# A change to a kernel

A Trainium2 kernel in Tile. Each change is traced through the code before it is run; then its result is given, and at the end why.

## The inputs

From the reference program:

~~~python
D_MODEL = 1024
BATCH = 1
SEQ = 1024
DEPTH = 2
DEC_BATCH = 8
DEC_SEQ = 4
PAST_LEN = 2048
PAGE_SIZE = 128
N_AB_LAYERS = (DEPTH + 1) // 2
N_C_LAYERS = DEPTH // 2
MIX_WIDTH = D_MODEL
POOL_WIDTH = MIX_WIDTH // 2
POOL_WINDOWS = (2, 4, 8, 16)
POOL_GROUP = POOL_WIDTH // len(POOL_WINDOWS)
POOL_STATE = max(POOL_WINDOWS) - 1
SSM_WIDTH = MIX_WIDTH - POOL_WIDTH
SSM_GROUP = 16
SSM_GROUPS = SSM_WIDTH // SSM_GROUP
SSM_STATE = 64
SSM_CHUNK = 128
ATT_HEADS = 16
HEAD_DIM = 64
ATT_WIDTH = ATT_HEADS * HEAD_DIM
DILATED_PATTERNS = ((128, 1), (512, 4), (2048, 16))
MAX_WINDOW = max(w for w, _ in DILATED_PATTERNS)
ATT_BLOCK = 128
FFN_HIDDEN = -(-(8 * D_MODEL) // (3 * 256)) * 256
RMS_EPS = 1e-6
kernel_name = 'hybrid_pool_s5_dilated_attn_step'
~~~

The reference program's inputs, by name, type and shape:

~~~text
x_prompt: float32 [1, 1024, 1024]
x_sample: float32 [8, 4, 1024]
state_pool: float32 [1, 8, 15, 512]
state_s5: float32 [1, 8, 32, 64, 2]
cache_k: float32 [1, 8, 2048, 16, 64]
cache_v: float32 [1, 8, 2048, 16, 64]
norm_gains: float32 [2, 4, 1024]
ab_w_in: float32 [1, 1024, 1024]
ab_pool_w: float32 [1, 4, 128, 128]
ab_pool_scale: float32 [1, 512]
ab_lambda_re: float32 [1, 32, 64]
ab_lambda_im: float32 [1, 32, 64]
ab_log_dt: float32 [1, 32]
ab_b_re: float32 [1, 32, 64, 16]
ab_b_im: float32 [1, 32, 64, 16]
ab_c_re: float32 [1, 32, 16, 64]
ab_c_im: float32 [1, 32, 16, 64]
ab_d: float32 [1, 512]
ab_w_glu: float32 [1, 512, 512]
ab_b_glu: float32 [1, 512]
ab_w_out: float32 [1, 1024, 1024]
c_w_qkv: float32 [1, 1024, 3072]
c_w_o: float32 [1, 1024, 1024]
ffn_w_gate: float32 [2, 1024, 2816]
ffn_w_up: float32 [2, 1024, 2816]
ffn_w_down: float32 [2, 2816, 1024]
~~~

## The kernel

This version passes the check below. Parts that the changes do not touch are left out, as marked.

~~~python
import math
from contextlib import ExitStack
import concourse.bass as bass
import concourse.tile as tile
from concourse import mybir
from concourse.masks import make_identity
from concourse._compat import with_exitstack
F32 = mybir.dt.float32
BF16 = mybir.dt.bfloat16
F32R = mybir.dt.float32r
AF = mybir.ActivationFunctionType
ALU = mybir.AluOpType
# ... lines 13 to 15 left out
ORDER = ("inputs rotate out outputs turn states turn_u scan sums".split(),
         "inputs rotate mix0 mix1 outputs turn scan mix2 means split".split())
PLAIN_V = (1, 5)
PLAIN_U = 3
P = 128
DM = 1024
KT = 8
SEQ = 1024
NB = 8
TS = 4
NT = SEQ + NB * TS
# ... lines 27 to 29 left out
HALF = NT // 2
HID = 2816
HT = HID // P
L = 8
NG = 32
EPS = 1e-6
POOLW = (2, 4, 8, 16)
PI2_A = 6.28125
PI2_B = 0.0019350051879882812
PI2_C = 3.01991598196e-07
MAGIC = 12582912.0
PIF = 3.1415925
NEG = -3.0e38
def dram_ap(base, offset, pattern):
    return bass.AP(tensor=base.tensor, offset=base.offset + offset, ap=[list(x) for x in pattern])
@with_exitstack
def step_kernel(ctx, tc, x_prompt, x_sample, state_pool, state_s5, cache_k, cache_v, norm_gains,
                w_in, pool_w, pool_scale, lambda_re, lambda_im, log_dt, b_re, b_im, c_re, c_im,
                d_skip, w_glu, b_glu, w_out, w_qkv, w_o, w_gate, w_up, w_down, mask_strip,
                y_prompt, y_sample, pool_prompt, s5_prompt, k_prompt, v_prompt, pool_sample,
                s5_sample, k_sample, v_sample, taps=None):
    nc = tc.nc
    taps = taps or {}
    V, A, G, T = nc.vector, nc.scalar, nc.gpsimd, nc.tensor
    mult, add, sub = ALU.mult, ALU.add, ALU.subtract
    class Scope:
# ... lines 56 to 58 left out
        def close(self):
            self.cm.__exit__(None, None, None)
    const = ctx.enter_context(tc.tile_pool(name="const", bufs=1))
    wpool = ctx.enter_context(tc.tile_pool(name="wpool", bufs=3))
    dram = ctx.enter_context(tc.tile_pool(name="dram", bufs=1, space=DRAM))
    uid = [0]
    banks = []
    class Banks:
        def __init__(self, name, mm=4, tp=2, tq=0):
            self.mm, self.tp, self.tq = mm, tp, tq
            self.kinds, self.turn = "", -1
            self.cm = tc.tile_pool(name=name, bufs=1, space=PSUM, reuse_waits="tile")
            self.pool = self.cm.__enter__()
            banks.append(self)
        def close(self):
            assert banks.pop() is self
            self.cm.__exit__(None, None, None)
    def nm(s):
        uid[0] += 1
        return f"{s}_{uid[0]}"
    def mmbank():
        return banks[-1].pool.tile([P, 512], F32, name=nm("mm"), tag="mm", bufs=banks[-1].mm)
    def linbank():
        b = banks[-1]
        if not b.kinds:
            return mmbank()
        b.turn += 1
        return dict(m=mmbank, p=tpbank, q=tqbank)[b.kinds[b.turn % len(b.kinds)]]()[:, 0:512]
    def tpbank():
        return banks[-1].pool.tile([P, 1024], F32, name=nm("tp"), tag="tp", bufs=banks[-1].tp)
    def tqbank():
        if not banks[-1].tq:
            return tpbank()
        return banks[-1].pool.tile([P, 1024], F32, name=nm("tq"), tag="tq", bufs=banks[-1].tq)
    Banks("psum0")
# ... lines 94 to 105 left out
        return wpool.tile([P, 1024], F32, name=nm("wraw"), tag="wraw", bufs=2)
    def wsplit(raw, a=KT, rows=P, lo_eng=G):
# ... lines 108 to 110 left out
        lo_eng.tensor_tensor(lo[:rows], raw[:rows], hi[:rows].bitcast(F32), op=sub)
        return (hi.rearrange("p (a b) -> p a b", a=a), lo.rearrange("p (a b) -> p a b", a=a))
    def weights(src, a=KT, rows=P, dma=nc.sync, lo_eng=G):
        raw = wraw()
        if callable(src):
            src(raw)
        else:
            dma.dma_start(raw.rearrange("p (a b) -> p a b", a=a), src)
        return wsplit(raw, a, rows, lo_eng)
    def psub(o, a, b):
        G.tensor_tensor(o, a, b, op=sub)
    def pcopy(o, a):
        G.tensor_copy(o, a)
    def wcols(w, ncols, c0, n=P):
        return dram_ap(w, c0, [[ncols, P], [P * ncols, KT], [1, n]])
    def split(hi, lo, src, scale=None):
        if scale is None:
            A.copy(hi, src)
            V.tensor_tensor(lo, src, hi.bitcast(F32), op=sub)
        else:
            A.activation(hi, src, AF.Copy, scale=scale)
            V.scalar_tensor_tensor(lo, src, scale, hi.bitcast(F32), op0=mult, op1=sub)
# ... lines 133 to 136 left out
    def lin_first(ws, x, consumes):
        for nt in NTILES:
            for w, c in zip(ws, consumes):
# ... lines 140 to 151 left out
    norm_scope = []
    def open_norms(name, side="left", hb=2):
        norm_scope.append(Scope(name, side))
        norm_scope[-1].hb = hb
    def norm():
        return norm_scope[-1].pool
# ... lines 158 to 166 left out
    def prenorm(i, h, gain, x):
        rows = P if i < 8 else NB * TS
        r = rstd_of(h[:rows], rows)
        xs = norm().tile([P, DM], F32, name=nm("xs"), tag="xs", bufs=norm_scope[-1].hb - 1)
# ... lines 171 to 175 left out
        split(x[0][:, :, c], x[1][:, :, c], pt[:, :, :rows])
    class Whole:
        def __init__(self, x):
            self.x = x
        def first(self, i, pt, state):
            c = slice(i * P, i * P + pt.shape[-1])
            split(self.x[0][:, :, c], self.x[1][:, :, c], pt)
        def second(self, i, state):
            pass
        def third(self, i, state):
            pass
    class Blocks:
        def __init__(self, xp, Y):
            self.xp, self.blk, self.made = xp, {}, {}
            self.homes = {0: (((Y.pool, "q0"), ("B11", "B21")), ((Y.pool, "q2"), ("T1", "T2")),
                              ((xp, "xc"), ("B22", "T3")), ((xp, "xd"), ("T4",))),
                          1: (((Y.pool, "q1"), ("B11", "B21")), ((Y.pool, "q3"), ("T1", "T2")),
                              ((xp, "xa"), ("T3",)), ((xp, "xb"), ("B22",)), ((xp, "xe"), ("T4",)))}
# ... lines 194 to 226 left out
        def first(self, i, pt, state):
# ... lines 228 to 233 left out
                t = self.xp.tile([P, 4, 4, c.stop - c.start], F32, name=nm("tmp"), tag="tmp", bufs=1)
# ... lines 235 to 242 left out
    class Boundary:
# ... lines 244 to 276 left out
        def first(self):
# ... lines 278 to 343 left out
    def xtiles(name, side):
        sc = Scope(name, side)
        sc.x = tuple(sc.pool.tile([P, KT, NT], F32R, name=name + e) for e in "hl")
# ... lines 347 to 426 left out
    ang, are, tmp, tmp2, k = ptile("ang"), ptile("are"), ptile("tmp"), ptile("tmp2"), ptile("kk")
# ... lines 428 to 430 left out
    V.tensor_scalar(k, k, MAGIC, None, op0=sub)
# ... lines 432 to 438 left out
    A.activation(tmp, red, AF.Sin, scale=0.5)
# ... lines 440 to 444 left out
    A.activation(r8, are, AF.Exp, scale=8.0)
    lp_re, lp_im = ptile("lpre", NG * 9), ptile("lpim", NG * 9)
    lpr, lpi = lp_re.rearrange("p (k g) -> p k g", k=9), lp_im.rearrange("p (k g) -> p k g", k=9)
    def cmul(orr, oi, ar, ai, br, bi, eng=V, t=None):
        t1, t2 = t or (tmp, tmp2)
        tt(t1, ai, bi, mult, eng)
# ... lines 451 to 453 left out
        tt(orr, orr, t1, sub, eng)
        tt(oi, oi, t2, add, eng)
# ... lines 456 to 464 left out
    rvr, rvi = (ptile(n, NG * L).rearrange("p (k g) -> p k g", k=L) for n in ("rvr", "rvi"))
    for j in range(L):
        V.tensor_copy(rvr[:, j], lpr[:, L - 1 - j])
        V.tensor_copy(rvi[:, j], lpi[:, L - 1 - j])
# ... lines 469 to 477 left out
    V.tensor_scalar(nr, lpr[:, 1], 1.0, None, op0=sub)
    tt(den, lre, lre, mult)
    tt(tmp, lim, lim, mult)
    tt(den, den, tmp, add)
    V.reciprocal(den, den)
    tt(fr, nr, lre, mult)
    tt(tmp, lpi[:, 1], lim, mult)
    tt(fr, fr, tmp, add)
    tt(fr, fr, den, mult)
    tt(fi, lpi[:, 1], lre, mult)
    tt(tmp, nr, lim, mult)
    tt(fi, fi, tmp, sub)
    tt(fi, fi, den, mult)
    fis = ptile("fis")
    V.tensor_scalar(fis, fi, sgn, None, op0=mult)
# ... lines 493 to 497 left out
    tt(bst, bst, bt, sub)
    tt(g16(bss), g16(bsw), bc(fr), mult)
    tt(g16(bt), g16(braw), bc(fis), mult)
    tt(bss, bss, bt, add)
# ... lines 502 to 513 left out
    lin_first([weights(wcols(w_in, DM, m * P), lo_eng=V) for m in order[:4]], x0, [consume[m] for m in order[:4]])
    h0, h0s = small("h0", 256), small("h0s", 256)
    rawri = qtile("wt", 8 * 144)
# ... lines 517 to 529 left out
    for q in range(4):
        wq = weights(wcols(w_in, DM, order[4 + q] * P), lo_eng=V)
# ... lines 532 to 536 left out
        g4 = lambda t: t.rearrange("p (g s i) -> p g s i", g=8, s=L)
        tt(g4(vp), v3k(bst, L), pw(rvr, 0, L), mult)
        tt(g4(vt), v3k(bss, L), pw(rvi, 0, L), mult)
        V.scalar_tensor_tensor(vp, vt, sgn, vp, op0=mult, op1=sub)
# ... lines 541 to 548 left out
        w, ws, wt = qtile("w", 8 * 144), qtile("ws", 1024, tag="big0"), qtile("wt", 8 * 144)
        w4, wt4 = (t.rearrange("p (g k i) -> p g k i", g=8, k=9) for t in (w, wt))
        tt(w4, v3k(c1, 9), pw(lpr, 0, 9), mult)
        tt(wt4, v3k(c2, 9), pw(lpi, 0, 9), mult)
        tt(w, w, wt, sub)
        nc.sync.dma_start(tabs["w"][q], w)
        wt8 = g4(qtile("wt8", 1024, tag="big1"))
        tt(g4(ws), v3k(c2, L), pw(lpr, 1, 9), mult)
        tt(wt8, v3k(c1, L), pw(lpi, 1, 9), mult)
        V.scalar_tensor_tensor(g4(ws), g4(ws), -1.0, wt8, op0=mult, op1=sub)
        nc.sync.dma_start(tabs["ws"][q], ws)
        for hf in range(2):
# ... lines 561 to 569 left out
            for g in range(4):
                gi = q * 8 + hf * 4 + g
                V.scalar_tensor_tensor(kt3[0:16, g, P:P + 16], idn16, dT[0:16, gi:gi + 1],
                                       kt3[0:16, g, P:P + 16], op0=mult, op1=add)
# ... lines 574 to 578 left out
        G.memset(ec3[:, :, 0:1], 1.0)
        G.memset(es3[:, :, 0:1], 0.0)
        steps = [(j, 0, 1 << j) for j in range(6)] + [(6, 0, 32), (6, 32, 32)]
        for j, c0, n in steps:
            pr = phr[:, j, gs].unsqueeze(2).to_broadcast([P, 8, n])
            pi = phi[:, j, gs].unsqueeze(2).to_broadcast([P, 8, n])
            t1 = e1[:, :8 * n].rearrange("p (g c) -> p g c", g=8)
            t2 = e2[:, :8 * n].rearrange("p (g c) -> p g c", g=8)
            d0 = (1 << j) + c0
            cmul(ec3[:, :, d0:d0 + n], es3[:, :, d0:d0 + n], ec3[:, :, c0:c0 + n], es3[:, :, c0:c0 + n], pr, pi,
                 eng=G, t=(t1, t2))
# ... lines 590 to 592 left out
    tabS.close()
    prepS.close()
    x0S.close()
    yS = YTiles("y0", "left")
    plS = Scope("pool", "right")
    plp = plS.pool
    nc.sync.dma_start(dram_ap(pool_sample, 0, [[15 * 512, NB], [512, 11], [1, 512]]),
                      dram_ap(state_pool, 4 * 512, [[15 * 512, NB], [512, 11], [1, 512]]))
    class Pool:
        def __init__(self, g):
            self.g, self.win = g, POOLW[g]
            self.up = u_all[:, g, :SEQ].rearrange("p (s c) -> p s c", s=L)
            self.un = u_all[:, g, SEQ:].rearrange("p (t b) -> p t b", t=TS)
            self.wg = plp.tile([P, P], F32, name=nm("wg"), tag="wg", bufs=2)
            nc.sync.dma_start(self.wg, dram_ap(pool_w, g * P * P, [[P, P], [1, P]]))
            self.sp = plp.tile([P, P], F32, name=nm("sp"), tag="sp", bufs=2)
            nc.sync.dma_start(self.sp[0:120], dram_ap(state_pool, g * P, [[512, 120], [1, P]]))
            self.tl = plp.tile([P, 16], F32, name=nm("tl"), tag="tl", bufs=2)
            G.tensor_copy(self.tl.rearrange("p (c s) -> p s c", c=2), self.up[:, :, 126:128])
        def states(self):
            g, up = self.g, self.up
            self.es = es = plp.tile([P, 19, NB], F32, name=nm("es"), tag="es", bufs=1)
# ... lines 615 to 621 left out
            rows = plp.tile([32, 256], F32, name=nm("rows"), tag="rows", bufs=1)
            A.copy(rows[:, 0:P], pt[0:32, 0:P])
            A.copy(rows[0:16, P:256], pt[0:16, P:256])
            nc.sync.dma_start(dram_ap(pool_prompt, g * P, [[512, 15], [1, P]]), rows[1:16, P:256])
            for t in range(TS):
                nc.sync.dma_start(dram_ap(pool_sample, (11 + t) * 512 + g * P, [[15 * 512, NB], [1, P]]),
                                  rows[t * NB:(t + 1) * NB, 0:P])
        def sums(self):
            cur, curs, sh = self.up, self.es, 1
            while sh < self.win:
                nx = plp.tile([P, NT], F32, name=nm("nx"), tag="nx", bufs=2)[:, :SEQ].rearrange("p (s c) -> p s c", s=L)
                if sh < L:
                    V.tensor_tensor(nx[:, sh:], cur[:, sh:], cur[:, :L - sh], op=add)
                V.tensor_tensor(nx[:, :sh, 1:], cur[:, :sh, 1:], cur[:, L - sh:, 0:127], op=add)
                V.tensor_copy(nx[:, :sh, 0:1], cur[:, :sh, 0:1])
                ns = plp.tile([P, 19, NB], F32, name=nm("ns"), tag="ns", bufs=2)
                V.tensor_copy(ns[:, :sh], curs[:, :sh])
                V.tensor_tensor(ns[:, sh:], curs[:, sh:], curs[:, :19 - sh], op=add)
                cur, curs, sh = nx, ns, sh * 2
            self.cur, self.curs = cur, curs
        def means(self):
            win, cur, up = self.win, self.cur, self.up
            self.d = d = plp.tile([P, NT], F32, name=nm("d"), tag="nx", bufs=2)
            dv = d[:, :SEQ].rearrange("p (s c) -> p s c", s=L)
            V.scalar_tensor_tensor(dv, cur, 1.0 / win, up, op0=mult, op1=sub)
            V.scalar_tensor_tensor(d[:, SEQ:].rearrange("p (t b) -> p t b", t=TS), self.curs[:, 15:19], 1.0 / win, self.un,
                                   op0=mult, op1=sub)
            for n in range(win - 1):
                s, c = n % L, n // L
                V.scalar_tensor_tensor(dv[:, s, c:c + 1], cur[:, s, c:c + 1], 1.0 / (n + 1), up[:, s, c:c + 1],
                                       op0=mult, op1=sub)
        def split(self):
            d = self.d
            self.dp = [wpool.tile([P, 1, 1024], F32R, name=nm("dhl"), tag="wraw", bufs=2) for _ in range(2)]
            self.ds = [plp.tile([P, 1, NB * TS], F32R, name=nm("dhs"), tag="dhs", bufs=2) for _ in range(2)]
            self.w = [plp.tile([P, 1, P], F32R, name=nm("wgs"), tag="wgs", bufs=2) for _ in range(2)]
            for (hi, lo), src in ((self.w, self.wg), (self.ds, d[:, SEQ:]), (self.dp, d[:, :SEQ])):
                A.copy(hi[:, 0], src)
                psub(lo[:, 0], src, hi[:, 0].bitcast(F32))
        def mix(self, part):
            g = self.g
            sc = vecT[:, g:g + 1]
            if part == 2:
                lin(self.w, self.ds, lambda n0, n, ps: split(*yS.sample(g), ps, scale=sc), nts=((0, NB * TS),), kt=1)
                return
            def scaled(n0, n, ps):
                for c, hi, lo in yS.prompt(g, n0, n0 + n):
                    split(hi, lo, ps[:, c], scale=sc)
# ... lines 670 to 674 left out
    usm = s5.tile([40, 8, L, 16], F32, name="usm")
    hch = [[s5.tile([P, 4, 129], F32, name=nm("hc")) for _ in range(2)] for _ in range(2)]
    class Quarter:
# ... lines 678 to 687 left out
        def load2(self):
            q = self.q
            self.tz = wpool.tile([P, 8, P], F32, name=nm("tz"), tag="wlo", bufs=4)
            for s in range(L):
# ... lines 692 to 701 left out
        def turn(self):
            us = self.us
            self.u = s5.tile([P, 8, L, 16], F32, name=nm("u"), tag="u", bufs=1)
# ... lines 705 to 717 left out
        def out(self):
            for hf in range(2):
# ... lines 720 to 722 left out
                for c, hi, lo in yS.prompt(4 + self.q, hf * 512, hf * 512 + 512):
                    split(hi, lo, pt[:, c])
# ... lines 725 to 727 left out
            split(*yS.sample(4 + self.q), pt[:, 0:32])
    class Half:
# ... lines 730 to 744 left out
        def inputs(self):
            Q = self.Q
            self.pa = tpbank().rearrange("p (g c) -> p g c", g=4)
            self.pb = banks[-1].pool.tile([P, 512], F32, name=nm("pb"), tag="pb", bufs=1).rearrange("p (g c) -> p g c", g=4)
# ... lines 749 to 752 left out
        def rotate(self):
# ... lines 754 to 759 left out
            G.tensor_tensor(self.v1, self.v1, self.v2, op=add)
        def scan(self):
            Q, gg = self.Q, self.v2
            for g in range(4):
                gi = self.n * 4 + g
                V.tensor_tensor_scan(gg[:, g], r8[:, gi:gi + 1].to_broadcast([P, P]), self.v1[:, g], 0.0, op0=mult, op1=add)
            G.tensor_tensor(self.hs[:, :, 1:129], gg, Q.es[:, self.gs], op=mult)
# ... lines 767 to 790 left out
    banks[-1].close()
    Banks("psums5", mm=5, tp=1)
    quarters = [Quarter(q) for q in range(4)]
    halves = [Half(n) for n in range(8)]
    with tc.manual_schedule():
# ... lines 796 to 800 left out
        for pair in hch:
            for t in pair:
                G.memset(t[:, :, 0:1], 0.0)
# ... lines 804 to 808 left out
        pools[0].split()
        for n in range(11):
# ... lines 811 to 816 left out
            for step in ORDER[hf]:
# ... lines 818 to 841 left out
                elif step == "split" and q + 1 < 4:
                    pools[q + 1].split()
# ... lines 844 to 849 left out
    V.tensor_tensor(hf_[:, :, 0], he[:, 0:64], he[:, 192:256], op=sub)
    V.tensor_tensor(hf_[:, :, 1], he[:, 64:128], he[:, 128:192], op=add)
# ... lines 852 to 854 left out
    V.tensor_tensor(r3(h0), r3(h0), b8(l4r), op=mult)
    V.tensor_tensor(r3(h0s), r3(h0s), b8(l4i), op=mult)
    V.tensor_tensor(h0, h0, h0s, op=add)
    V.tensor_tensor(r3(h0), r3(h0), vs, op=add)
# ... lines 859 to 864 left out
    banks[-1].close()
    Banks("psum0b")
    s5S.close()
    plS.close()
    uS.close()
    with tc.tile_pool(name="glu", bufs=2) as glu:
        wg = [weights(dram_ap(w_glu, j * 256, [[512, P], [P * 512, 4], [1, 256]]), a=4) for j in range(2)]
        for y in yS.q:
            n = y.shape[-1]
            z = glu.tile([P, 4, 288], F32, name=nm("z"), tag="z")
            G.tensor_tensor(z[:, :, :n], y[:, 0, 4:8].bitcast(F32), y[:, 1, 4:8].bitcast(F32), op=add)
            sg = glu.tile([P, 4, 288], F32, name=nm("sg"), tag="sg")
            for m in range(4):
                wh, wl = wg[m // 2]
# ... lines 879 to 883 left out
            for m in range(4):
                V.tensor_tensor(z[:, m, :n], z[:, m, :n], sg[:, m, :n], op=mult)
                split(y[:, 0, 4 + m], y[:, 1, 4 + m], z[:, m, :n])
    hA = hscratch("hA")
    hB = hscratch("hB")
    hC = hscratch("hC")
    def proj_out(w, Y, xS, consume_tile, side):
        po = Scope(nm("po"), side)
        ct = po.pool.tile([P, 8, 256], F32, name=nm("ct"))
        banks[-1].close()
        Banks(nm("psump"), mm=2, tp=2, tq=1)
        tiles = Tiles(consume_tile)
        for qs in ((0, 2), (1, 3)):
            yo = [xS.pool.tile([P, KT, Y.q[q].shape[-1]], F32, name=nm("yo"), tag=t, bufs=1) for q, t in zip(qs, ("xa", "xb"))]
            for m in range(KT):
                wt = weights(wcols(w, DM, m * P))
                for q, o in zip(qs, yo):
                    lin(wt, (Y.q[q][:, 0], Y.q[q][:, 1]), lambda a, n, ps: A.copy(o[:, m], ps), nts=((0, o.shape[-1]),))
            for q, o in zip(qs, yo):
                for i in range(2):
                    tiles(2 * q + i, lambda k, i=i, o=o: o[:, k, i * P:(i + 1) * P])
                if q == 1:
                    tiles(8, lambda k, o=o: o[:, k, 256:288])
            tiles.flush()
        return po, ct
    def tap_h(name, i, h):
        if name in taps:
            rows = P if i < 8 else 32
            nc.sync.dma_start(taps[name][i * P:i * P + rows], h[:rows])
    def xblocks(name, side, Y):
        sc = Scope(name, side)
        for tag, n in (("xa", 8 * 288), ("xb", 8 * 272), ("xc", 16 * 256), ("xd", 8 * 256), ("xe", 8 * 272), ("tmp", 2048),
                       ("S12", 1024), ("S34", 1024)):
            sc.pool.tile([P, n], F32, name=nm(tag), tag=tag, bufs=1)
        sc.B = Blocks(sc.pool, Y)
        return sc
    x1S = xblocks("x1", "right", yS)
    open_norms("n1", "right")
    g01 = gain_bcast(0, 1, "g01")
    g02 = gain_bcast(0, 2, "g02")
    def out0(i, ysrc):
        def stored(h, i):
            hA[0](h, i, False)
            tap_h("h1", i, h)
        return Boundary(i, ysrc, g01, load_x, stored, g02, x1S.B)
    poc = proj_out(w_out, yS, x1S, out0, "left")
    norm_scope.pop().close()
    def ffn(layer, xS, Y, poc, after, side):
        po, ct = poc
        blk = xS.B.blk
        base = layer * DM * HID
        hd = dram.tile([HT, P, NT], F32, name=nm("hd"))
        four = lambda t: t.rearrange("p k (i c) -> p k i c", i=2)
        class Weights:
            def __init__(self, w, c, raws):
                self.raws, self.gate = raws, w is w_gate
                for j, raw in enumerate(raws):
                    nc.sync.dma_start(raw, dram_ap(w, base + c * 256 + j * 512 * HID, [[HID, P], [P * HID, 4], [1, 256]]))
            def split(self, early=False):
                r0, r1 = (four(r) for r in self.raws)
                a11, a21, a12, a22 = r0[:, :, 0], r0[:, :, 1], r1[:, :, 0], r1[:, :, 1]
                new = lambda n: wpool.tile([P, 1024], F32R, name=nm(n), tag=n, bufs=4)
                def pair(src, two=True):
                    hi, lo = (new(n).rearrange("p (k i c) -> p k i c", k=4, i=2) for n in ("whi", "wlo"))
                    if not two:
                        hi, lo = hi[:, :, 0], lo[:, :, 0]
                    A.copy(hi, src)
                    (V if early and src is S34 else G).tensor_tensor(lo, src, hi.bitcast(F32), op=sub)
                    return hi, lo
                half = lambda t, i: (t[0][:, :, i], t[1][:, :, i])
                S12, S34 = (xS.pool.tile([P, 4, 2, P], F32, name=nm(n), tag=n, bufs=1) for n in ("S12", "S34"))
                self.w = {"A11": pair(a11, False)}
                V.tensor_tensor(S12[:, :, 0], a21, a22, op=add)
                V.tensor_tensor(S12[:, :, 1], S12[:, :, 0], a11, op=sub)
                t = pair(S12)
                self.w["S1"], self.w["S2"] = half(t, 0), half(t, 1)
                t = pair(r1)
                self.w["A12"], self.w["A22"] = half(t, 0), half(t, 1)
                V.tensor_tensor(S34[:, :, 0], a11, a21, op=sub)
                V.tensor_tensor(S34[:, :, 1], a12, S12[:, :, 1], op=sub)
                t = pair(S34)
                self.w["S3"], self.w["S4"] = half(t, 0), half(t, 1)
        def seven(w, pairs, bank, C, evac):
            def prod(a, b):
                ps = bank()
                o = 0
                for pair in pairs:
                    wh, wl = w.w[a]
                    bh, bl = blk[b, pair]
                    n = QUARTERS[pair][1]
                    for k in range(4):
                        mm3(ps[:, o:o + n], wh[:, k], wl[:, k], bh[:, k], bl[:, k], k == 0, k == 3)
                    o += n
                return ps
            plus = lambda o, ps, x: V.tensor_tensor(o, ps, x, op=add)
            c11, c22, c12, c21 = C
            A.copy(c11, prod("A11", "B11"))
            plus(c22, prod("S2", "T2"), c11)
            plus(c11, prod("A12", "B21"), c11)
            evac(c11, 0, 0)
            plus(c21, prod("S3", "T3"), c22)
            p5 = prod("S1", "T1")
            plus(c12, p5, c22)
            plus(c22, p5, c21)
            evac(c22, 1, 1)
            plus(c12, prod("S4", "B22"), c12)
            evac(c12, 0, 1)
            plus(c21, prod("A22", "T4"), c21)
            evac(c21, 1, 0)
        def hidden(c, first, second, pairs, bank, tiles):
            t1, t2 = tiles(), tiles()
            got = dict(zip(((0, 0), (1, 1), (0, 1), (1, 0)), t1))
            def act(w, o):
                if w.gate:
                    A.activation(o, o, AF.Silu)
            def put(o, i, j):
                act(second, o)
# ... lines 1001 to 1011 stand in the diff
            x = Weights(w, c, raws(kind))
            x.split(c < 2)
            return x
# ... lines 1015 to 1021 stand in the diff
        banks[-1].close()
        gb = Banks(nm("psumg"))
        big = lambda: [f.pool.tile([P, HALF], F32, name=nm("c"), tag=f"c{j}", bufs=2) for j in range(4)]
# ... lines 1025 to 1034 stand in the diff
        Y.close()
        Banks(nm("psumd"), mm=2, tp=2, tq=1)
        d = Scope(nm("down"), side)
        d2 = Scope(nm("down"), {"left": "right", "right": "left"}[side])
        for pool, bufs in ((d.pool, 4), (d2.pool, 2)):
# ... lines 1040 to 1042 left out
        def hids(ts, pool, bufs):
            out = []
            for t in ts:
# ... lines 1046 to 1049 left out
                G.tensor_tensor(lo, raw, hi.bitcast(F32), op=sub)
                out.append((hi, lo))
            return out
        banks[-1].kinds = "mmqpp"
        chunks = [range(t, t + 2) for t in range(0, HT - 4, 2)] + [range(HT - 4, HT)]
        for j, ts in enumerate(chunks):
            side2 = j == len(chunks) - 2
            hs = hids(ts, *((d2.pool, 2) if side2 else (d.pool, 4)))
            ws = [weights(dram_ap(w_down, base + t * P * DM, [[DM, P], [P, KT], [1, P]])) for t in ts]
            def one(m, q, us):
# ... lines 1060 to 1064 left out
                yo = y[q][:, m]
                if j == 0:
                    A.copy(yo, ps[:, :n])
                else:
                    V.tensor_tensor(yo, ps[:, :n], yo, op=add)
            if len(ts) == 2:
# ... lines 1071 to 1073 left out
                if side2:
                    d2.close()
                continue
            tiles = Tiles(after())
            for e, q in enumerate(LAST_QUARTERS):
                if e == 1:
                    banks[-1].kinds = ""
# ... lines 1081 to 1083 left out
                for i in range(2):
                    tiles(2 * q + i, lambda k, q=q, i=i: y[q][:, k, i * P:(i + 1) * P])
                if e == 1:
# ... lines 1087 to 1089 left out
                    tiles(8, lambda k: ys[:, k])
            tiles.flush()
        d.close()
# ... lines 1093 to 1104 left out
    ffn(0, x1S, yS, poc, after0, "left")
    norm_scope.pop().close()
# ... lines 1107 to 1119 left out
    STG = dict(qb=(DM, 2), kt=(DM, 4), pr=(DM, 2), qvS=(DM, 2), ft=(NT, 2), tok=(DM, 2), sh=(DM, 2), sl=(DM, 2), knT=(DM, 1))
    for tag in ("pr", "tok", "ft", "knT", "sh", "sl", "qb", "kt", "qvS"):
        w, bufs = STG[tag]
        stg.pool.tile([P, w], F32, name=nm(tag), tag=tag, bufs=bufs)
    def rows_ap(cache, b, r, stride, n, c):
        w = DM if c is None else 512
# ... lines 1126 to 1133 left out
    class Project:
        def __init__(self, m, part):
            self.m, self.part, self.begun = m, part, False
        def load(self):
            self.raw = wraw()
            nc.scalar.dma_start(self.raw.rearrange("p (a b) -> p a b", a=KT),
                                wcols(w_qkv, 3 * DM, self.part * DM + self.m * P))
        def weights(self):
            self.w = wsplit(self.raw)
        def group(self, nt):
            if not self.begun:
                self.begun = True
                st = lambda n, w, dt_, tag, bufs: stg.pool.tile([P, w], dt_, name=nm(n), tag=tag, bufs=bufs)
                if self.part == 0:
                    th, tl = {0: ("pr", "pr"), 1: ("tok", "tok")}.get(self.m, ("sh", "sl"))
# ... lines 1149 to 1155 left out
        def evac(self, n0, n, ps):
            a, c = n0 // P, (min(n0 + n, SEQ) - n0) // P
            nat = lambda t: t[:, :SEQ].rearrange("p (c s) -> p s c", s=L)[:, a:a + c]
            src = ps[:, 0:c * P].rearrange("p (s c) -> p s c", s=c)
            if self.part == 0:
                A.activation(nat(self.hi), src, AF.Copy, scale=0.125)
                V.scalar_tensor_tensor(nat(self.lo), src, 0.125, nat(self.hi).bitcast(F32), op0=mult, op1=sub)
# ... lines 1163 to 1170 left out
        def out(self):
# ... lines 1172 to 1186 left out
            if part == 1:
                hi = stg.pool.tile([P, SEQ], F32R, name=nm("kh"), tag="sh", bufs=2)
# ... lines 1189 to 1197 left out
    class Keys:
# ... lines 1199 to 1214 left out
        def first(self):
# ... lines 1216 to 1224 left out
            if i <= TS:
                q = stg.pool.tile([P, DM], F32, name=nm("qb"), tag="qb", bufs=2)
                A.copy(q, self.queries(selq[:, i - 1, b:b + 1].to_broadcast([64, P])))
                G.tensor_tensor(self.pr, self.k, q, op=mult)
            else:
                V.tensor_tensor(self.pr, self.k, self.queries(selh[:, i - TS - 1, b]), op=mult)
        def second(self):
# ... lines 1232 to 1241 left out
            V.tensor_reduce(dst, self.pr.rearrange("p (h e) -> p h e", h=16), axis=AX.X, op=add)
    def new_rows():
# ... lines 1244 to 1250 left out
        V.tensor_reduce(sW.rearrange("p t (k a) -> p k t a", a=2), own.rearrange("p k (t a) b -> p k t a b", a=2), axis=AX.X, op=add)
# ... lines 1252 to 1255 left out
    V.tensor_reduce(selw, ident[0:32, 0:32].rearrange("p (b t) -> p b t", t=TS), axis=AX.X, op=add)
    selq = stg.pool.tile([64, TS, NB], F32R, name="selq")
    V.tensor_tensor(selq.rearrange("p t b -> p (t b)"), ident[0:64, 0:32], ident[0:64, 32:64], op=add)
# ... lines 1259 to 1263 left out
    qS = stg.pool.tile([NB * TS, DM], F32, name="qS", tag="qvS", bufs=2)
    kS = stg.pool.tile([NB * TS, DM], F32, name="kS", tag="qvS", bufs=2)
    vS = stg.pool.tile([NB * TS, DM], F32, name="vS", tag="qvS", bufs=2)
    nc.sync.dma_start(strip, dram_ap(mask_strip, 0, [[DM, P], [1, DM]]))
    plan = [Project(m, part) for part in range(3) for m in range(KT)]
    for a in plan[:4]:
        a.load()
        a.weights()
    banks[-1].kinds = "mmqpp"
    for nt in (NTILES[2], NTILES[0], NTILES[1]):
        for a in plan[:4]:
            a.group(nt)
    banks[-1].kinds = "mmq"
    for a in plan[4:6]:
        a.load()
    for a in plan[:4]:
        a.out()
    vraws = {}
    def value_load(hd):
        if hd < 16:
            vr = vraws[hd] = ap_.tile([P, 8, 64], F32, name=nm("vrh"), tag="vrh", bufs=1)
# ... lines 1285 to 1287 left out
    def keys_slot(n):
# ... lines 1289 to 1294 left out
        while begun[0] < min(len(keys), n):
            keys[begun[0]].first()
            begun[0] += 1
    with tc.manual_schedule():
        plan[4].weights()
        prev = None
        for j, a in enumerate(plan):
            if j < 4:
                continue
            for g, nt in enumerate(NTILES):
                a.group(nt)
                if g == 0:
                    if j + 1 < len(plan):
                        plan[j + 1].weights()
# ... lines 1309 to 1313 left out
                if slot == 0:
                    A.copy(qh[0:32], qS)
                    V.tensor_tensor(qh[32:64], qS, qh[0:32].bitcast(F32), op=sub)
# ... lines 1317 to 1326 left out
    stg.close()
    x2S.close()
    y1S = YTiles("y1", "right")
    at = Scope("at", "left")
    ap_ = at.pool
    for tag, w, dt_, bufs in (("od", DM, F32, 1), ("vst", DM, F32R, 2), ("ph", 512, F32R, 3), ("pl", 512, F32R, 3),
                              ("yt", 256, F32, 2), ("zp", 6 * P, F32R, 1), ("vrh", 512, F32, 1)):
        ap_.tile([P, w], dt_, name=nm(tag), tag=tag, bufs=bufs)
    class Head:
        def __init__(self, hd):
            self.hd = hd
            self.hp, a = divmod(hd, 2)
            self.own = own = slice(64 * a, 64 * a + 64)
            self.oth = oth = slice(64 - 64 * a, 128 - 64 * a)
            t = lambda n: ap_.tile([P, SEQ], F32R, name=nm(n), tag=n, bufs=2)
            self.qs, self.kh, self.kl = t("qs"), t("kh"), t("kl")
            for dst, src in ((self.qs[own], qTd[0]), (self.kh[own], kTd[0]), (self.qs[oth], qTd[1]),
                             (self.kh[oth], kTd[0]), (self.kl[own], kTd[1])):
                nc.sync.dma_start(dst.bitcast(F32), src[self.hp][own])
        def steps(self):
            vr = vraws.pop(self.hd)
            vst = self.vst = ap_.tile([P, 8, P], F32R, name=nm("vst"), tag="vst", bufs=2)
            A.copy(vst[:, :, 0:64], vr)
            self.v32 = v32[self.hd % 2]
            G.tensor_copy(self.v32[:, :, 0:64], vr[:, 0:2])
            yield
            for i in (slice(0, 4), slice(4, 8)):
                psub(vst[:, i, 64:128], vr[:, i], vst[:, i, 0:64].bitcast(F32))
                yield
            value_load(self.hd + 1)
    heads = [Head(0)]
    v32 = [ap_.tile([P, 2, P], F32, name=nm("v32")) for _ in range(2)]
    for t in v32:
        G.memset(t[:, :, 64:128], 0.0)
    NK = 324
    smask = ap_.tile([64, NK], F32, name="smask")
    nc.sync.dma_start(smask, dram_ap(mask_strip, P * DM, [[NK, 64], [1, NK]]))
    hsel = ap_.tile([P, 16], F32, name="hsel")
    nc.sync.dma_start(hsel, dram_ap(mask_strip, P * DM + 64 * NK, [[16, P], [1, 16]]))
    sc = {"smask": smask, "hsel": hsel}
    value_load(0)
    def sample_setup():
        sH2 = sc["sH2"] = ap_.tile([64, NB, 2, 2, 16], F32, name="sH2")
        for par in range(2):
            V.tensor_copy(sH2[:, :, :, par], sH[64 * par:64 * par + 64])
        z = sc["z"] = ap_.tile([P, 6, P], F32R, name="z", tag="zp", bufs=1)
        V.tensor_scalar(z, ident.unsqueeze(1).to_broadcast([P, 6, P]), 0.0, None, op0=mult)
    banks[-1].close()
    at_banks = Banks("psum1")
    def bank(tag, bufs):
        return at_banks.pool.tile([P, 512], F32, name=nm(tag), tag=tag, bufs=bufs)
    vpieces, vsplit = {}, {}
    def vpiece(idx):
# ... lines 1380 to 1385 left out
        else:
            raw = ap_.tile([P, 1024], F32, name=nm("vraw"), tag="vraw", bufs=1)
# ... lines 1388 to 1400 left out
    class Sample:
# ... lines 1402 to 1431 left out
        def scores(self):
            pt = self.pt = bank("s", 3)[0:64]
            b, sH2 = self.b, sc["sH2"]
# ... lines 1435 to 1438 left out
        def masked(self):
            pt, smask = self.pt, sc["smask"]
            self.pT = ap_.tile([64, NK], F32, name=nm("pT"), tag="pT", bufs=1)
            m1 = ap_.tile([64, 1], F32, name=nm("m1"), tag="m1", bufs=1)
            self.mx = ap_.tile([64, 1], F32, name=nm("mx"), tag="mx", bufs=1)
            V.tensor_tensor_reduce(out=self.pT[:, 0:320], in0=pt[:, 0:320], in1=smask[:, 0:320], scale=-1.0,
                                   scalar=-NEG, op0=add, op1=ALU.min, accum_out=m1)
            V.tensor_tensor_reduce(out=self.pT[:, 320:NK], in0=pt[:, 384 + TS * self.b:384 + TS * (self.b + 1)],
                                   in1=smask[:, 320:NK], scale=-1.0, scalar=m1, op0=add, op1=ALU.min, accum_out=self.mx)
        def exp(self):
            self.l = ap_.tile([64, 1], F32, name=nm("l"), tag="l", bufs=1)
# ... lines 1450 to 1453 left out
        def back(self):
            pn, pT = bank("s", 3), self.pT
# ... lines 1456 to 1459 left out
            T.transpose(pn[0:4, 192:256], pT[:, 320:NK], ident[0:64, 0:64])
        def place(self):
            z, pn = sc["z"], self.pn
            sn = ap_.tile([P, P], F32R, name=nm("sn"), tag="sn", bufs=1)
            sw = ap_.tile([4, P], F32R, name=nm("sw"), tag="sw", bufs=1)
# ... lines 1465 to 1469 left out
            tmp = ap_.tile([P, 2, 16], F32, name=nm("tmp"), tag="tmp", bufs=1)
            self.parts = [(sn[:, 0:64], sn[:, 64:128], pn[:, 0:64]), (sw[:, 0:64], sw[:, 64:128], pn[0:4, 192:256]),
                          (diag(0, P, 0, 144, 4), diag(0, P, 64, 144, 4), far),
                          (diag(0, 64, 512, 160, 2), diag(0, 64, 576, 160, 2), hv[:, 0]),
                          (diag(64, 64, 528, 160, 2), diag(64, 64, 592, 160, 2), tmp[64:])]
            A.copy(tmp[64:], hv[:, 1])
# ... lines 1476 to 1478 left out
        def place_lo(self):
            for hi, lo, src in self.parts:
                V.tensor_tensor(lo, src, hi.bitcast(F32) if hasattr(hi, "bitcast") else hi, op=sub)
        def piece(self, i):
# ... lines 1483 to 1496 left out
            if u:
                vpieces.pop(idx)
                vpiece(idx + 3)
        def product(self, i):
            j, u = divmod(i, 2)
            idx = self.b * 8 + j
            if i % 8 == 0:
                self.po = bank("so", 1)
# ... lines 1505 to 1507 left out
            if j in PLAIN_V:
                T.matmul(self.po, st.bitcast(F32), vpieces[idx][:rr, cs], start=i % 8 == 0, stop=i % 8 == 7)
                if u:
                    vpieces.pop(idx)
# ... lines 1512 to 1514 left out
            T.matmul(self.po, st, hi[:rr, cs], start=i % 8 == 0, stop=False)
            T.matmul(self.po, st, lo[:rr, cs], start=False, stop=i % 8 == 7)
        def own(self, c):
            if c == 0:
                self.od = ap_.tile([P, DM], F32, name=nm("od"), tag="od", bufs=1)
# ... lines 1520 to 1532 left out
            self.of = ap_.tile([64, P], F32, name=nm("of"), tag="of", bufs=1)
# ... lines 1534 to 1541 left out
    class Row:
# ... lines 1543 to 1553 left out
        def masked(self, part, ps):
            c0, n = part * 512, ps.shape[-1]
            if part == 0:
                wt = (self.i // 2 + 1) * 256
                self.p = ap_.tile([P, wt], F32, name=nm("Pr"), tag=f"P{wt}", bufs=2)
            mx = ap_.tile([P, 1], F32, name=nm("mxp"), tag="mxp", bufs=8)
            off = (7 - self.i) * P + c0
            V.tensor_tensor_reduce(out=self.p[:, c0:c0 + n], in0=ps, in1=strip[:, off:off + n], scale=-1.0,
                                   scalar=self.mx if part else -NEG, op0=add, op1=ALU.min, accum_out=mx)
# ... lines 1563 to 1570 left out
    class Chunk:
# ... lines 1572 to 1574 left out
        def transposes(self):
            pt = self.pt = bank("pt", 2).rearrange("p (j q) -> p j q", j=2)
# ... lines 1577 to 1584 left out
        def hi(self):
            self.ph = ap_.tile([P, 2, 256], F32 if self.direct else F32R, name=nm("ph"), tag="ph", bufs=3)
            for a, b in self.parts():
                A.copy(self.ph[:, a, b], self.pt[:, a, b])
        def lo(self):
            if self.direct:
                return
            self.pl = ap_.tile([P, 2, 256], F32R, name=nm("pl"), tag="pl", bufs=3)
            for a, b in self.parts():
                V.tensor_tensor(self.pl[:, a, b], self.pt[:, a, b], self.ph[:, a, b].bitcast(F32), op=sub)
        def values(self):
            u = self.u
            if self.j0 == 0:
                u.po = bank("po", 2)
                for r in range(2):
                    T.transpose(u.po[:, 256 + r * P:256 + (r + 1) * P], u.rows[r].l.to_broadcast([P, P]), ident)
            for j in range(2):
                k = self.j0 + j
                c = slice(P, 256) if k == u.nb - 1 else slice(0, 256)
                if self.direct:
                    T.matmul(u.po[:, c], u.h.v32[:, k], self.ph[:, j, c], start=k == 0, stop=k == u.nb - 1)
                    continue
                T.matmul(u.po[:, c], u.h.vst[:, k], self.ph[:, j, c], start=k == 0, stop=False)
                T.matmul(u.po[:, c], u.h.vst[:, k], self.pl[:, j, c], start=False, stop=k == u.nb - 1)
    class Unit:
        def __init__(self, h, ip):
            self.h, self.ip, self.nb = h, ip, 2 * ip + 2
            l = ap_.tile([P, 2], F32, name=nm("lp"), tag="lp", bufs=12)
            self.rows = [Row(h, 2 * ip, l), Row(h, 2 * ip + 1, l)]
            self.chunks = [Chunk(self, j) for j in range(0, self.nb, 2)]
        def fold(self):
            h = self.h
            self.yt = ap_.tile([P, 256], F32, name=nm("yt"), tag="yt", bufs=2)
            A.copy(self.yt[h.own], self.po[h.oth, 0:256])
        def scale(self):
            h = self.h
            V.tensor_tensor(self.yt[h.own], self.po[h.own, 0:256], self.yt[h.own], op=add)
            V.tensor_tensor(self.yt[h.own], self.po[h.own, 256:512], self.yt[h.own], op=mult)
# ... lines 1623 to 1630 left out
    with tc.manual_schedule():
# ... lines 1632 to 1638 left out
        while n < 16 * NS + VLAG + 3:
            made = []
            if n < 16 * NS:
# ... lines 1642 to 1652 left out
                next(hsteps, None)
# ... lines 1654 to 1662 left out
            todo, ready = ready, []
# ... lines 1664 to 1668 left out
            for row in todo:
# ... lines 1670 to 1672 left out
            normed = todo
# ... lines 1674 to 1678 left out
            if VLAG <= n < 16 * NS + VLAG:
                c = chunks[n - VLAG]
                c.values()
                if c is c.u.chunks[-1]:
# ... lines 1683 to 1693 left out
    for k in range(KT):
        split(*y1S.sample(k), ysa[:, k].rearrange("p t b -> p (t b)"))
    at_banks.close()
    Banks("psum2")
    at.close()
    smp.close()
    x3S = xblocks("x3", "left", y1S)
    open_norms("n3", "left")
    g11 = gain_bcast(1, 1, "g11")
    g12 = gain_bcast(1, 2, "g12")
    def out1(i, ysrc):
        def stored(h, i):
            hC[0](h, i, False)
            tap_h("h3", i, h)
        return Boundary(i, ysrc, g11, lambda t, ii: hB[1](t, ii, False), stored, g12, x3S.B)
    poc = proj_out(w_o, y1S, x3S, out1, "right")
    norm_scope.pop().close()
    def after1():
        open_norms("n4", "left", hb=3)
        gpost = gain_bcast(1, 3, "g13")
        def done(i, ysrc):
            def stored(h, i):
                if i < 8:
                    nc.sync.dma_start(dram_ap(y_prompt, i * P * DM, [[DM, P], [1, DM]]), h)
                else:
# ... lines 1719 to 1721 left out
    ffn(1, x3S, y1S, poc, after1, "right")
    norm_scope.pop().close()
    banks[-1].close()
def extra_inputs():
# ... lines 1726 to 1737 left out
    smask = logc(2048 + t - np.concatenate([near, far, half, new], axis=1))
    hsel = np.tile(np.eye(16, dtype=np.float32), (8, 1))
    return {"mask_strip": np.concatenate([strip.ravel(), smask.ravel(), hsel.ravel()])}
# ... lines 1741 to 1745 left out
def kernel(**inputs):
# ... lines 1747 to 1751 left out
    given = [(n, np.ascontiguousarray(inputs[n])) for n in _INS] + list(extra_inputs().items())
    for name, a in given:
        arrays[f"in_{name}_dram"] = a
        args.append(nc.dram_tensor(f"in_{name}_dram", a.shape, mybir.dt.from_np(a.dtype), kind="ExternalInput").ap())
    for i, shape in enumerate(_OUTS):
        args.append(nc.dram_tensor(f"out_{i}_dram", shape, F32, kind="ExternalOutput").ap())
# ... lines 1758 to 1761 left out
~~~

## The check

Each version is built for the chip and then run in the instruction-level simulator with its race detector on. The run must end, and the outputs must be finite and agree with the reference within bounds. A version can fail by a data race, a semaphore race, a deadlock, NaN or inf, wrong values, a read of memory that it has not written, or a refusal by the build. The simulator fills memory that was never written with NaN and refuses most reads of bytes that still belong to an earlier tile. Tile gives a tile its slot at its first write; tiles of one tag take their slots in the order in which the code first writes them, while other ready work may be reordered; a deadlock over slots is found when the kernel is built. The race detector takes semaphore waits and drains, with what follows from them, as order. Queue order serves between TensorE's matmuls and transposes, except in the row-tile case below; on another engine it does not order a compute instruction's write after an earlier compute instruction's read, whatever the distance. It also counts as data races, when nothing orders them, two engines on one PSUM bank and 32-partition quadrant, reads included; two matmuls from different row tiles of one tiling mode into one bank and quadrant; and two Pool instructions in which different Q7 cores both read or both write the same 16 partitions, the cores being counted from each operand's start partition. A wait on an engine's compute instruction covers its earlier compute instructions. Most reads of SBUF or PSUM bytes last written under another tensor's name are refused, padding included.

## Change 1, to the kernel above

~~~diff
--- before.py
+++ after.py
@@ -1001,11 +1001,14 @@
                 (V if i == j == 0 or c < 2 else G).tensor_tensor(o, o, got[i, j], op=mult)
                 o0 = j * HALF + (256 if pairs[0] else 0)
                 nc.scalar.dma_start(hd[2 * c + i][:, o0:o0 + o.shape[-1]], o)
-            seven(first, pairs, bank, t1, lambda o, i, j: act(first, o))
+            together = first.gate and pairs == (0,)
+            seven(first, pairs, bank, t1, lambda o, i, j: None if together else act(first, o))
+            if together:
+                act(first, ct[:, 0:4])
             seven(second, pairs, bank, t2, put)
         def raws(kind):
             if kind:
-                t = xS.pool.tile([P, 2, 4, 256], F32, name=nm("raw2"), tag="tmp", bufs=1)
+                t = xS.pool.tile([P, 2, 4, 256], F32, name=nm("raw2"), tag=kind, bufs=1)
                 return [t[:, h] for h in range(2)]
             return [wraw().rearrange("p (k c) -> p k c", k=4) for _ in range(2)]
         def split(w, c, kind):
@@ -1015,7 +1018,7 @@
         single = lambda: mmbank()[:, 0:256]
         parts = lambda: iter([[ct[:, j] for j in range(4 * e, 4 * e + 4)] for e in range(2)]).__next__
         for c in range(2):
-            wg, wu = split(w_gate, c, 0), split(w_up, c, 0)
+            wg, wu = split(w_gate, c, None), split(w_up, c, None if c else "xe")
             hidden(c, wg, wu, (0,), single, parts())
         po.close()
         f = Scope(nm("ffn"), side)
@@ -1025,10 +1028,10 @@
         two = lambda: gb.pool.tile([P, 1024], F32, name=nm("pp"), tag="pp", bufs=4)[:, 256:256 + HALF]
         for c in (1, 0):
             if c == 0:
-                wu = split(w_up, c, 1)
-            hidden(c, wu, split(w_gate, c, 0), (1,), lambda: two()[:, 256:HALF], lambda: [t[:, 256:HALF] for t in big()])
+                wu = split(w_up, c, "tmp")
+            hidden(c, wu, split(w_gate, c, None), (1,), lambda: two()[:, 256:HALF], lambda: [t[:, 256:HALF] for t in big()])
         for c in range(2, HT // 2):
-            hidden(c, split(w_gate, c, 0), split(w_up, c, 1), (0, 1), two, big)
+            hidden(c, split(w_gate, c, None), split(w_up, c, "tmp"), (0, 1), two, big)
         gb.close()
         f.close()
         xS.close()
~~~

### Trace

1. The diff, in order.
 - Hunk 1a, `hidden`: for a gate-first call with `pairs == (0,)`, four per-block `Silu` calls become one on `ct[:, 0:4]`, SBUF, [P, 4, 256].
 - Hunk 1b, `raws`: the `raw2` tile takes `tag=kind` instead of always `"tmp"`; its shape stays [P, 2, 4, 256] F32 in `xS.pool`, `bufs=1`.
 - Hunk 2, first loop: the gate uses `None` (two `wraw` tiles); up uses `"xe"` at c = 0 and `None` at c = 1.
 - Hunk 3, later loops: 0 becomes `None` and 1 becomes `"tmp"`.

2. Hunk 1a: does one Silu give the same values? `parts()` makes a new iterator at each trip, so `t1, t2 = tiles(), tiles()` gives t1 = `ct[:, 0..3]` and t2 = `ct[:, 4..7]` for c = 0 and again for c = 1. In the printed loops `first` is `wg` in the first loop, so `first.gate` is true and `together` holds. The blocks are c11, c22, c12, c21, the four entries of t1.

3. Does any product in `seven` read a block after its old activation, so that deferral changes a value? After `evac(c11, 0, 0)` c11 is not read again. c22 is last read by `plus(c22, p5, c21)`, and `plus(c12, p5, c22)` comes before that. c12 and c21 end at their own evac. Deferring therefore leaves the arithmetic alone. `put` for `second` multiplies `got[i, j]`, and the combined `act(first, ct[:, 0:4])` stands before `seven(second, ...)`. Tile sees the overlap of the view and the blocks and orders it. Operand: ScalarE, SBUF to SBUF, in place, 1024 fp32 per partition, legal.

4. Hunk 3: `if kind:` treats `None` as 0 and `"tmp"` as 1. In the (1, 0) loop, c = 1 keeps its earlier `wu`, and c = 0 uses `"tmp"`. The loop from c = 2 to 10 uses `"tmp"` for up. The same tags as before result, so nothing changes there.

5. Hunk 2: who owns tag `"xe"`? `xblocks` declares `("xe", 8 * 272)` with `bufs=1`, 2176 fp32 per partition. `raw2` needs 2 * 4 * 256 = 2048, so it fits without growth. The other owner is in `Blocks.homes`: for pair 1, `((xp, "xe"), ("T4",))`. Pair 1 is 272 columns wide, and hi plus lo of T4 is 2 * 4 * 272 = 2176 elements, the exact size of the tag. So the one slot of `"xe"` is the home of T4 for pair 1.

6. In which order does the code first write the two? `proj_out` runs `for qs in ((0, 2), (1, 3))`, feeds the tiles of quarters 1 and 3 and of the samples, then calls `tiles.flush()`. After it come `norm_scope.pop().close()` and `ffn(0, x1S, ...)`. The bodies of `Blocks` and `Tiles` are partly left out. In `ffn`, however, the printed lines up to the first pair-1 product write no block: they only fetch `blk[b, pair]` in `seven`. The norm scope that the blocks come from is already closed. So T4 for pair 1 is written in `proj_out`, ahead of `raw2` of c = 0.

7. Could T4 of pair 1 be dead by then, so that its slot is free? `plus(c21, prod("A22", "T4"), c21)` reads `blk["T4", 1]` in every `hidden` whose pairs contain 1: `(1,)` at c = 1 and c = 0, then `(0, 1)` for c = 2 to 10. The last read is at c = 10, after 11 trips. The release of that tile depends on all these reads.

8. Does `raw2` in `"xe"` have to wait for that release? With one slot, its first write is `nc.sync.dma_start(raw, ...)` in `Weights.__init__` at c = 0, first loop. T4 holds the slot, so this DMA waits for T4's last read.

9. Can T4's last reads run without this DMA, other ready work being reordered? At c = 0 `split` takes `whi` and `wlo` tiles, four slots each, from `wpool`. The up weights of c = 0 take theirs, written by `A.copy(hi, src)` from `raw2` or from `S12`/`S34` built on it. Gate and up of every later c take the same tags, first written in code order, so they come after. The same holds for `S12` and `S34` with `bufs=1`: the up trip of c = 0 writes them before c = 1 does. The A22 weights of c = 2 to 10 are therefore behind `raw2`.

10. A second link points the same way. c = 0 writes `ct` in `po`, and `put` reads and stores it only after its up products. `po.close()` precedes the `ffn` scope, but the placement of that scope is not needed: the `whi`/`wlo` chain closes the cycle alone.

11. The cycle is thus: `raw2` DMA waits on the release of T4 (pair 1); T4's release waits on `prod("A22", "T4")` up to c = 10; those products need weight tiles that follow the c = 0 up split in tag order; that split reads `raw2`. For comparison, `"tmp"` has no such holder in the later loops, since its earlier user there is a temporary `t` of `Blocks.first`. At c = 1 `kind` is `None` and the up weights use `wraw`, so only the c = 0 trip is caught. `ffn(1, ...)` would repeat it.

12. Could it show as stale data instead? Tile holds the write until the slot's release, so no overwriting of T4 takes place. Space is unchanged, and no new operand breaks an engine rule.

13. Weighing: the Silu merge is sound, and the tag renaming alone is neutral. Putting the c = 0 up weights into `"xe"` asks for a slot whose owner stays live until the end of the layer's FFN. That holds on every schedule, and the build's slot allocation should meet it first. The forecast is a deadlock over slots; what remains uncertain is the left-out body of `Blocks`.

Verdict before the run: it deadlocks (chance of passing: 5 in 100).

### Result

The version deadlocked.

~~~text
DeadlockException: Deadlock detected!
Tile wraw_800_4849 (needed by I-4851, InstDMACopy from kernel.py::941) is waiting for a slot of tag 'wraw' of pool 'wpool' (bufs=2); all of that tag's slots are held by wraw_788_4823, wraw_789_4824.
Tile raw2_763_4591 (needed by I-4592, InstDMACopy from kernel.py::941) is waiting for a slot of tag 'xe' of pool 'x1' (bufs=1); all of that tag's slots are held by blk_740_4494.
Tile raw2_919_5629 (needed by I-5630, InstDMACopy from kernel.py::941) is waiting for a slot of tag 'tmp' of pool 'x1' (bufs=1); all of that tag's slots are held by raw2_862_5334.
If the tiles on a line above must be live at the same time, raise bufs= for their tag or give some of them another tag.
  line 1761, in kernel: with tile.TileContext(nc, schedule_with_timeline_sim=True) as tc:
~~~

## Trying a fix

Steps 5 to 11 found this: `raw2_763_4591` is the c = 0 up tile, and `blk_740_4494`, holding `xe`, is T4 of pair 1. The `wraw` and `tmp` lines queue behind it. A repair needs a staging slot whose holder ends before `ffn`; `tmp` already serves `raw2`.

~~~diff
--- before.py
+++ after.py
@@ -1019,5 +1019,5 @@
         parts = lambda: iter([[ct[:, j] for j in range(4 * e, 4 * e + 4)] for e in range(2)]).__next__
         for c in range(2):
-            wg, wu = split(w_gate, c, None), split(w_up, c, None if c else "xe")
+            wg, wu = split(w_gate, c, None), split(w_up, c, None if c else "tmp")
             hidden(c, wg, wu, (0,), single, parts())
         po.close()
~~~

The holder of `tmp` at that point is the temporary of `Blocks.first`, likely last read before `tiles.flush()` ends, so its release needs nothing from `ffn`. The tile has 2048 fp32, exactly the tag's size. Later `raw2` tiles wait only for the c = 0 splits. The c = 0 up weights still stay out of `wraw`, and the merged Silu remains. The left-out reads of the temporary, and any fault the deadlock hid, are the remaining risk. Chance of passing: 88 in 100.

The patched version passed the check.

The run confirms that the deadlock goes once the c = 0 up tile leaves `xe`; the patched version was not run on a chip. The left-out body of `Blocks` stays unread, so the release of its temporary remains a guess that the pass supports. The patch cures the fault. It gives up the separate `xe` slot: `raw2` now follows that temporary in `tmp`. `ffn(1, ...)` runs the same mended line. Two sentences of the try need correcting. The slot's holder need not end before `ffn`: it is enough that its last use does not wait for the staged tile, as with the gate's `wraw` tiles, for which the up tiles waited before the change. And each later `raw2` waits for the `raw2` before it in `tmp`, which from c = 3 on is not a c = 0 tile. The Silu merge was not tested alone.

## Why change 1 failed

The rule that decides the case is Tile's: tiles of one tag are first written in the order in which the code writes them, and a one-slot tag passes on only when its holder's last use is done. Before the change, both splits of the first loop took `wraw` tiles, and `raw2` only ever used `tmp`, so no staged weights stood behind a block that later trips still read.

On a chip. The build stops while the instructions are being ordered, so no program exists and nothing reaches a chip.

The trace in hindsight. Steps 5 to 9 and 11 decided it. The message bears out the held `xe` slot; that the block is T4 of pair 1 follows from `homes`, and step 9's chain over `whi` and `wlo` from the printed code. Two details, in steps 3 and 13, are false, and two, in steps 6 and 11, are loose. Step 3: "c22 is last read by `plus(c22, p5, c21)`"; that call writes c22 and reads p5 and c21, so the last read among the `plus` calls is `plus(c12, p5, c22)`. Step 6: "The norm scope that the blocks come from" can hold of their values only; `homes` places their tiles in `Y.pool` and `xp`. Step 13: the owner "stays live until the end of the layer's FFN"; T4's last read is at c = 10, before the down projection. Step 11 names only the temporary as the earlier user of `tmp` in the later loops; from the second `raw2` on, the holder is the `raw2` before, as the message's `tmp` line shows. None touches the verdict. Step 6's order of first writes rested partly on the left-out body of `Blocks`; the message settles that a block held the slot. The patched version bears out step 11's remark that `tmp` has no such holder, now in the first loop too.

To carry over. When a staging tile is moved onto another tag, find which tiles hold that tag's slots when the code first writes it, and whether the last use of each needs, through data or through slot order, work that waits for the staged tile; if that is so for every holder, no slot ever frees. With `bufs=1` one such holder is enough.
